# A change to a kernel

A Trainium2 kernel in raw Bass. Each change is traced through the code before it is run; then its result is given, and at the end why.

## The inputs

From the reference program:

~~~python
D_MODEL = 1024
BATCH = 1
SEQ = 512
DEPTH = 2
N_MEM = 256
EPS = 1e-6
HEAD_DIM = 128
RET_HEADS = D_MODEL // (2 * HEAD_DIM)
RET_DK = HEAD_DIM
RET_DV = HEAD_DIM
RET_CHUNK = 128
ROPE_BASE = 10000.0
HG_HEADS = D_MODEL // (2 * HEAD_DIM)
HG_DK = HEAD_DIM
HG_DV = HEAD_DIM
HG_CHUNK = 64
F_FLOOR = 1e-6
DSA_HEADS = D_MODEL // HEAD_DIM
DSA_HD = HEAD_DIM
DSA_BRANCHES = ((128, 1), (512, 4), (2048, 16))
DSA_BLOCK = 128
REL_BUCKETS = 32
REL_MAX_DIST = 2048
XA_HEADS = 4
XA_HD = D_MODEL // XA_HEADS
D_FF = ((8 * D_MODEL // 3 + 127) // 128) * 128
CONV_W = 3
N_EVEN = (DEPTH + 1) // 2
N_ODD = DEPTH // 2
EV_SIZES = (RET_HEADS * RET_DK, RET_HEADS * RET_DK, RET_HEADS * RET_DV, RET_HEADS * RET_DV,
            HG_HEADS * HG_DK, HG_HEADS * HG_DK, HG_HEADS * HG_DV, HG_HEADS * HG_DV)
EV_IN = sum(EV_SIZES)
EV_OUT = RET_HEADS * RET_DV + HG_HEADS * HG_DV
OD_IN = 3 * DSA_HEADS * DSA_HD
OD_OUT = DSA_HEADS * DSA_HD
CTX_LEN = 256
GRID_W = 64
A_GROUPS = 4
def setup_inputs(seed=0):
    out = dict(first_inputs(seed))
    for name, value in second_inputs(seed + 1).items():
        if name != "x":
            out[name + "_2"] = value
    return out
def setup_inputs(seed=0):
    import zlib
    import numpy as np
    out = dict(_drawn_inputs(seed))
    spreads = {}
    factors = {'ev_ret_norm_g': 4.965,
     'ev_hg_norm_g': 4.69,
     'od_q_norm_g': 8.0,
     'od_k_norm_g': 8.0,
     'xa_norm_g': 8.0,
     'xa_mem_norm_g': 8.0,
     'xa_q_norm_g': 8.0,
     'xa_k_norm_g': 8.0,
     'ffn_conv_b': 6.347,
     'norm_mix_w_2': 3.115,
     'norm_ffn_w_2': 3.083,
     'ab_sgu_norm_w_2': 8.0,
     'ab_sgu_b_2': 8.0,
     'ab_rel_bias_2': 8.0,
     'cd_decay_w_fwd_2': 4.219,
     'cd_decay_b_fwd_2': 22.373,
     'cd_decay_w_bwd_2': 3.999,
     'cd_decay_b_bwd_2': 22.876,
     'cd_head_norm_w_2': 8.0}
    for name, (base, spread) in spreads.items():
        noise = np.random.default_rng([zlib.crc32(name.encode()), seed]).standard_normal(out[name].shape)
        drawn = base * np.exp(spread * noise) if base else spread * noise
        out[name] = jnp.asarray(drawn.astype(out[name].dtype))
    for name, factor in factors.items():
        out[name] = (out[name] * factor).astype(out[name].dtype)
    return out
~~~

## The kernel

This version passes the check below. Parts that the changes do not touch are left out, as marked.

~~~python
from contextlib import ExitStack
import numpy as np
import concourse.bass as bass
from concourse import mybir
F32 = mybir.dt.float32
F32R = mybir.dt.float32r
I32 = mybir.dt.int32
ALU = mybir.AluOpType
ACT = mybir.ActivationFunctionType
AX = mybir.AxisListType
P = 128
D = 1024
KD = D // P
SEQ = 512
SIDE = 256
TX = SEQ // P
TS = SIDE // P
TALL = TX + TS
ALL = SEQ + SIDE
# ... lines 20 to 27 left out
KQ = 4
BANK = 512
ARENA = 20480
GRID_W = 64
N_BUCKETS = 32
WIN = 14
HEADS8 = 8
CHUNK = 64
# ... lines 36 to 54 left out
        same = (s >> (lv + 1)) == (t >> (lv + 1))
# ... lines 56 to 63 left out
    mult = ((delta >= 0) & (delta <= 128)).astype(int) + ((delta >= 0) & (delta % 4 == 0)) + (
        (delta >= 0) & (delta % 16 == 0))
# ... lines 66 to 104 left out
    plan, at = {}, 0
# ... lines 106 to 111 left out
        self.nc, self.ins, self.out = nc, ins, out
        sb = lambda n, s, dt=F32: ctx.enter_context(nc.sbuf_tensor(n, s, dt))
        base = -(-nc.sbuf_base // 32) * 32
        self.X = sb("X", [P, TALL, D])
# ... lines 116 to 148 left out
        self.ps = ctx.enter_context(nc.psum_tensor("ps", [P, 8, BANK], F32))
        self.landed = [ctx.enter_context(nc.semaphore(f"weights_landed_{i}")) for i in range(RING + ASIDE)]
        self.chunks, self.issued = [], 0
# ... lines 152 to 157 left out
        self.chunk_used, self.bank_free, self.h_ready, self.loads, self.begun = {}, {}, {}, [], []
# ... lines 159 to 174 left out
        hi, lo, home, side = self.hi, self.lo, self.home, self.side_home
# ... lines 176 to 186 left out
    def add_chunk(self, kt, cols, srcs, aside=False):
# ... lines 188 to 204 left out
        kt, cols, _ = self.chunks[i]
        s = self.slot_of[i]
        at = 2 * KD * SEQ + (s - RING) * KD * P
# ... lines 208 to 210 left out
        kt, cols, _ = self.chunks[i]
# ... lines 212 to 233 left out
        kt = self.chunks[c][0]
# ... lines 235 to 262 left out
    def wait_bank(self, pe, b):
        if b in self.bank_free:
            pe.wait_ge(*self.bank_free.pop(b))
# ... lines 266 to 286 left out
        self.k, self.engine, self.key, self.lane, self.total, self.base, self.held, self._handle = k, engine, key, lane, 0, 0, 0, None
# ... lines 288 to 294 left out
    def up(self, by):
        self.total += by
        if self.engine != "dma":
            self.k.latest[self.lane][self.engine] = (self.handle, self.total)
        return self.handle, by
# ... lines 300 to 309 left out
        engine, what = name.split(":")
# ... lines 311 to 328 left out
    def up(self, by):
        return self.shared.up(by)
class Lane:
    def __init__(self, k):
        self.k, self.bodies, self.size = k, {e: [] for e in ("pe", "act", "dve")}, 0
        self.at = {e: 0.0 for e in self.bodies}
# ... lines 335 to 342 left out
        for start, last, body, done in self.bodies[e]:
# ... lines 344 to 379 left out
    I, first = k.ins, {}
    def begin(name):
        first[name] = len(k.chunks)
# ... lines 383 to 387 left out
    def by_quarters(w, kt, ks=None):
# ... lines 389 to 392 left out
    def by_rows(w, kt, a=0, b=D):
# ... lines 394 to 418 left out
        gate, up = I["ffn_w_in"][l][:, 0:D_FF], I["ffn_w_in"][l][:, D_FF:2 * D_FF]
# ... lines 420 to 448 left out
def pipeline(k, name, n, mm, evac, end, banks=tuple(range(8)), owner=None):
    owner = owner or (lambda g: "dve" if g % 2 == 0 else "act")
    nb = len(banks)
    before = lambda g, who: sum(owner(x) == who for x in range(g))
    s_mm_done, s_dve_freed, s_act_freed, s_dve_chain, s_act_chain = stage_sems(k, name, "pe:mm_done", "dve:dve_freed", "act:act_freed", "dve:dve_chain", "act:act_chain")
    block = k.block
    bank = lambda g: k.ps[:, banks[g % nb], :]
# ... lines 456 to 497 left out
    bank = lambda g: k.ps[:, g % nx, :] if g < KD else k.ps[:, 4 + (g - KD) // 2, (g % 2) * SIDE:(g % 2 + 1) * SIDE]
# ... lines 499 to 603 left out
    k.bank_free, k.h_ready, k.normed = {}, {}, {}
    for g, group in enumerate(groups):
# ... lines 606 to 610 left out
def take(who, eng, dst, src, scale=1.0):
# ... lines 612 to 617 left out
    for dst, src in loads:
# ... lines 619 to 623 left out
def project_feature(k, name, first, cols, dst, tokens, act_fn=None, scale=None, loads=(), flow=True, lane=None,
                    banks=tuple(range(8)), hold=None, rows=None, asides=(), late=None):
# ... lines 626 to 632 left out
    before = lambda g, who: sum(owner(x) == who for x in range(g))
    nb = len(banks)
    counts = {"mm_done": len(groups), "dve_freed": before(len(groups), "dve"), "act_freed": before(len(groups), "act")}
# ... lines 636 to 676 left out
    def take_out(who, eng, i, freed):
        for g in of[i]:
            if owner(g) == who:
                x, j, (a, b) = groups[g]
                src, m = k.ps[0:width, banks[g % nb], 0:b - a], 2 * x + j
                eng.wait_ge(*s_mm_done(g + 1))
                if rows:
                    by, scales = rows
                    scales.wait(eng)
                    eng.tensor_tensor(dst(m, a, b), src, by(a, b), ALU.mult).then_inc(*freed.up(1))
                elif act_fn:
                    eng.activation(dst(m, a, b), src, act_fn).then_inc(*freed.up(1))
                else:
                    take(who, eng, dst(m, a, b), src, scale(m) if scale else 1.0).then_inc(*freed.up(1))
# ... lines 691 to 715 left out
def place(k, lane, size, pe_body, act_body, dve_body, done):
    if lane:
        lane.add(size, pe_body, act_body, dve_body, done)
        return
    @k.block.tensor
    def _(pe):
        for _ in pe_body(pe):
            pass
    @k.block.scalar
    def _(act):
        for _ in act_body(act):
            pass
    @k.block.vector
    def _(dve):
        for _ in dve_body(dve):
            pass
    done()
def project_rows(k, name, first, ncols, kt, tiles, evac, evac_on="both", y=None, loads=(), square=False, flow=True,
                 lane=None, banks=tuple(range(8))):
    nk, nt = -(-kt // KQ), len(tiles)
# ... lines 736 to 741 left out
    before = lambda g, who: sum(owner(x) == who for x in range(g))
    size = lambda q: min(KQ, kt - q * KQ)
    new_y = lambda i: y is not None and (i < nk or not once)
    nb = len(banks)
    ng = len(groups)
    counts = {"used": n, "dve_freed": before(ng, "dve"), "act_freed": before(ng, "act")}
# ... lines 748 to 757 left out
    bank = lambda g: k.ps[:, banks[g % nb], :]
# ... lines 759 to 792 left out
    def take_out(who, eng, i, link=None):
        if i % nk != nk - 1:
            return
        c = i // nk
        for x, t in enumerate(tiles):
            g = c * nt + x
            if owner(g) == who:
                eng.wait_ge(*s_used(i + 1))
                evac(who, eng, c, t, bank(g), link).then_inc(*(s_dve_freed if who == "dve" else s_act_freed).up(1))
# ... lines 802 to 844 left out
def project_token(k, name, first, ncols, dst, tiles, act_fn=None, loads=(), scaled=None, **where):
# ... lines 846 to 857 left out
    sums = k.ps[:, 0:4, :]
# ... lines 859 to 961 left out
def out_project(k, name, first, y, kt, gate=None, loads=(), early=(), flow=False, tiles=tuple(range(TX)),
                banks=tuple(range(8)), ahead=False, others=None, norm=True, turned=None):
    nk = -(-kt // KQ)
# ... lines 965 to 968 left out
    size = lambda q: min(KQ, kt - q * KQ)
# ... lines 970 to 988 left out
    bank = lambda c, t: k.ps[:, bank_of(c, t), :]
# ... lines 990 to 1153 left out
        self.bank, self.value, self.xn = bank, value, xn
# ... lines 1155 to 1161 left out
        at = lambda base: self.k.modT[self.l][:, base + kk, i:i + 1]
# ... lines 1163 to 1243 left out
def out_both(k, name, first, side_first, y, kt, gate, loads, l, which, early=()):
    nk = -(-kt // KQ)
    n = 2 * nk
    size = lambda q: min(KQ, kt - q * KQ)
# ... lines 1248 to 1262 left out
    halves, sums, rstd = k.stat[:, 16:24], k.stat[:, 0:TX], k.stat[:, 8:8 + TX]
# ... lines 1264 to 1348 left out
        act.activation(rstd, sums, ACT.Sqrt, scale=1.0 / D, bias=k.eps[:, 0:1]).then_inc(*s_root.up(1))
# ... lines 1350 to 1408 left out
    side = SideNorm(k, name, l, which, s_side_added, rows, (6, 7))
# ... lines 1410 to 1414 left out
        self.k, self.after, self.banks, self.seen = k, after, banks, []
# ... lines 1416 to 1427 left out
        ins = pe.matmul(k.ps[:, self.banks[0], :], k.ones[:], k.sum_of_squares, start=True, stop=True)
# ... lines 1429 to 1453 left out
class Memory:
    def __init__(self, k, name, side, gain, squares, total, scale, after, banks):
        self.k, self.side, self.gain, self.squares, self.total, self.scale = k, side, gain, squares, total, scale
        self.after, self.banks, self.seen = after, banks, []
# ... lines 1458 to 1467 left out
        at = kk % 2 * SIDE
# ... lines 1469 to 1485 left out
    def scalar(self, act, i):
# ... lines 1487 to 1494 left out
        if i == 4:
# ... lines 1496 to 1498 left out
            act.activation(k.token_scale[:, TX:TALL], ap(k.ps[:, self.banks[1], :], 0, [[2, TS]]), ACT.Sqrt, scale=1.0 / D,
                           bias=k.eps[:, 0:1]).then_inc(*self.s_root.up(1))
# ... lines 1501 to 1549 left out
def out_columns(k, name, first, quarters, home, gain, loads=(), flow=True):
    nk = len(quarters)
# ... lines 1552 to 1593 left out
    def _(act):
        k.join(act, "pe", "dve", "act", "pool")
        for q in range(nk):
            if q in fresh:
                src, at = quarters[q]
# ... lines 1599 to 1609 left out
    def _(dve):
        k.join(dve, "pe", "dve", "act", "pool")
        for q in range(nk):
            if q in fresh:
                src, at = quarters[q]
# ... lines 1615 to 1627 left out
    k.bank_free = {m: s_added(m + 1) for m in range(KD)}
    columns.done()
def head_norm(k, name, heads, w, dim, gain, scale_log=None, center=False, gate=None, sq=None, rr=None, ready=None,
# ... lines 1631 to 1635 left out
    per = len(heads[0])
    paired = paired and per == 2
    bank = lambda h: k.ps[:, base + h % 4, 0:w]
# ... lines 1639 to 1743 left out
def attention(k, name, units, nk, scores, table, v_of, width, out_of, bufs, end=0):
    L, Pb, PT = bufs
    sm = lambda what, u: k.stat[:, 16 + 8 * what + u % 8:17 + 8 * what + u % 8]
    nb = lambda it: -(-nk(it) // P)
# ... lines 1748 to 1750 left out
    for u, (h, it) in enumerate(units):
        tot += -(-nb(it) // 4)
        ev[u] = tot
    s_scores, s_logits, s_negmax, s_exp, s_recip, s_transposed, s_pt, s_pv, s_out = stage_sems(k, name, "pe:scores", "dve:logits", "dve:negmax", "act:exp", "dve:recip", "pe:transposed", "act:pt", "pe:pv", "dve:out")
    block = k.block
    sbank = lambda u, c: k.ps[:, 2 * (u % 2) + c, :]
# ... lines 1757 to 1760 left out
    def _(pe):
# ... lines 1762 to 1776 left out
        def do_pv(u):
            h, it = units[u]
            pe.wait_ge(*s_pt(ev[u]))
            if u >= 2:
                pe.wait_ge(*s_out(u - 1))
# ... lines 1782 to 1784 left out
            ins.then_inc(*s_pv.up(1))
# ... lines 1786 to 1793 left out
    def _(dve):
        def softmax_front(u):
            h, it = units[u]
            dve.wait_ge(*s_scores(u + 1))
            if u >= 2:
                dve.wait_ge(*s_exp(u - 1))
            w = nk(it)
            for a in range(0, w, BANK):
                b = min(w, a + BANK)
                src = sbank(u, a // BANK)[:, 0:b - a]
                tb = table(h, it, a, b) if table else None
                dst = L[:, u % 2, a:b]
                if tb is None:
                    ins = dve.tensor_copy(dst, src)
                elif len(tb.shape) == 3:
                    ins = dve.tensor_tensor(dst.rearrange("p (a b) -> p a b", b=tb.shape[2]),
                                            src.rearrange("p (a b) -> p a b", b=tb.shape[2]), tb, ALU.add)
                else:
                    ins = dve.tensor_tensor(dst, src, tb, ALU.add)
            ins.then_inc(*s_logits.up(1))
            dve.wait_ge(*s_logits(u + 1))
            dve.tensor_reduce(sm(0, u), L[:, u % 2, 0:w], AX.X, ALU.max,
                              negate=True).then_inc(*s_negmax.up(1))
        def take_out(u):
            h, it = units[u]
            r = sm(2, u)
            dve.wait_ge(*s_pv(u + 1))
            dve.reciprocal(r, sm(1, u)).then_inc(*s_recip.up(1))
            dve.wait_ge(*s_recip(u + 1))
            dve.tensor_scalar(out_of(h, it), k.ps[:, 6 + u % 2, 0:width], r, None, ALU.mult).then_inc(*s_out.up(1))
        for u in range(n + 4):
            if u < n:
                softmax_front(u)
            if u >= 4:
                take_out(u - 4)
    @block.scalar
    def _(act):
        def copy_pt(u):
            h, it = units[u]
            act.wait_ge(*s_transposed(u + 1))
            if u >= 2:
                act.wait_ge(*s_pv(u - 1))
            for c in range(0, nb(it), 4):
                m = min(4, nb(it) - c)
                act.copy(PT[:, u % 2, c:c + m, :],
                         k.ps[:, 4 + c // 4, 0:m * P].rearrange("p (a b) -> p a b", a=m)).then_inc(*s_pt.up(1))
        for u in range(n + 2):
            if u < n:
                h, it = units[u]
                act.wait_ge(*s_negmax(u + 1))
# ... lines 1844 to 1848 left out
                act.activation(Pb[:, u % 3, 0:w], L[:, u % 2, 0:w], ACT.Exp, bias=sm(0, u),
                               accum_out=sm(1, u)).then_inc(*s_exp.up(1))
            if u >= 2:
                copy_pt(u - 2)
def attention_across(k, name, units, nk, scores, table, v_of, chunks, bufs, first, ready, values, homes):
    L, Pb, PT, diag = bufs
    sm = lambda what, u: k.stat[:, 16 + 8 * what + u % 8:17 + 8 * what + u % 8]
    nb = lambda u: -(-nk(units[u][1]) // P)
    n = len(units)
    s_scores, s_logits, s_negmax, s_exp, s_recip, s_diag, s_turned, s_pt, s_pv, s_hi, s_lo = stage_sems(
        k, name, "pe:scores", "dve:logits", "dve:negmax", "act:exp", "dve:recip", "dve:diag", "pe:transposed", "act:pt",
# ... lines 1860 to 1869 stand in the diff
        k.stream(sp, first)
    @block.tensor
    def _(pe):
        def turn_tile(u):
            pe.wait_ge(*s_diag(u + 1))
            if u >= 2:
                pe.wait_ge(*s_pt(u - 1))
            else:
                k.wait_bank(pe, 2 + u)
            for c in range(nb(u)):
                ins = pe.matmul(tbank(u)[:, c * P:(c + 1) * P], Pb[:, u % 3, c * P:(c + 1) * P], diag[:, u % 2],
                                start=True, stop=True)
            ins.then_inc(*s_turned.up(1))
        def mix(u):
            h, it = units[u]
            pe.wait_ge(*s_pt(u + 1))
            for mark in values if u == 0 else ():
                pe.wait_ge(*mark)
            for c in range(chunks):
                if it == 0 and h < sets:
                    k.wait_bank(pe, obank(h, c))
            if it == 0 and h >= sets:
                pe.wait_ge(*s_lo(chunks * (h - sets + 1)))
            for c in range(chunks):
                for kt in range(nb(u)):
# ... lines 1895 to 1909 stand in the diff
                mix(u - 3)
    @block.vector
    def _(dve):
        def largest(u):
            h, it = units[u]
            dve.wait_ge(*s_scores(u + 1))
            src = sbank(u)
            if table:
                if u >= 2:
                    dve.wait_ge(*s_exp(u - 1))
                src = L[:, u % 2, 0:nk(it)]
                dve.tensor_tensor(src, sbank(u), table(h, it), ALU.add).then_inc(*s_logits.up(1))
                dve.wait_ge(*s_logits(u + 1))
            dve.tensor_reduce(sm(0, u), src, AX.X, ALU.max, negate=True).then_inc(*s_negmax.up(1))
        def weights(u):
            dve.wait_ge(*s_exp(u + 1))
            dve.reciprocal(sm(2, u), sm(1, u)).then_inc(*s_recip.up(1))
            dve.wait_ge(*s_recip(u + 1))
            if u >= 2:
                dve.wait_ge(*s_turned(u - 1))
            dve.tensor_scalar(diag[:, u % 2], k.ident, sm(2, u), None, ALU.mult).then_inc(*s_diag.up(1))
        def low(h):
            for c in range(chunks):
                m = chunks * h + c
                dve.wait_ge(*s_hi(m + 1))
                dve.tensor_tensor(k.slots[:, homes[m], 1, :], k.ps[:, obank(h, c), :],
# ... lines 1936 to 1946 left out
    def _(act):
        def copy_pt(u):
            act.wait_ge(*s_turned(u + 1))
            if u >= 2:
                act.wait_ge(*s_pv(u - 1))
            act.copy(PT[:, u % 2, 0:nb(u), :].rearrange("p a b -> p (a b)"), tbank(u)).then_inc(*s_pt.up(1))
        def high(h):
            act.wait_ge(*s_pv(TX * h + TX))
            for c in range(chunks):
                act.copy(k.slots[:, homes[chunks * h + c], 0, :], k.ps[:, obank(h, c), :]).then_inc(*s_hi.up(1))
        for u in range(n + 4):
            if u < n:
                act.wait_ge(*s_negmax(u + 1))
                if u >= 3:
                    act.wait_ge(*s_turned(u - 2))
                if u >= 8:
                    act.wait_ge(*s_recip(u - 7))
                src = L[:, u % 2, 0:nk(units[u][1])] if table else sbank(u)
                act.activation(Pb[:, u % 3, 0:nk(units[u][1])], src, ACT.Exp, bias=sm(0, u),
                               accum_out=sm(1, u)).then_inc(*s_exp.up(1))
            if u == n:
                k.hi_until(act, first + 2)
            if 2 <= u <= n + 1:
                copy_pt(u - 2)
            if u >= 7 and u % TX == 3:
# ... lines 1972 to 1999 stand in the diff
        k.stream(sp, end)
    @block.tensor
# ... lines 2002 to 2040 stand in the diff
            ins.then_inc(*s_pv.up(1))
        for u in range(n + 3):
            if u < n:
                score(u)
            if 2 <= u <= n + 1:
                turn_tiles(u - 2)
            if u >= 3:
                mix(u - 3)
# ... lines 2049 to 2066 stand in the diff
            dve.wait_ge(*s_exp(2 * u + 2))
            dve.reciprocal(sm(2, u), sm(1, u)).then_inc(*s_recip.up(1))
            dve.wait_ge(*s_recip(u + 1))
            if u >= 3:
                dve.wait_ge(*s_pv(u - 2))
# ... lines 2072 to 2129 stand in the diff
        for t in range(tiles):
            ins = pe.transpose(bank[:, t * P:(t + 1) * P], O[:, t, m * P:(m + 1) * P], k.ident)
        return ins
    pipeline(k, name, nf, mm, lambda who, e, m, bank, link: take(who, e, dst(m), bank[:, 0:tiles * P]), end)
class Arena:
    def __init__(self, k, base=None):
        self.t = k.arena[:] if base is None else base
        self.at = 0
        self.size = self.t.shape[1]
    def __call__(self, *dims):
# ... lines 2140 to 2142 left out
        assert self.at <= self.size, (self.at, self.size)
# ... lines 2144 to 2149 left out
    I = k.ins
# ... lines 2151 to 2201 left out
    k.bank_free = {}
    columns.done()
def bias_rows(k, row, picks, landed):
    s_picked, s_copied, s_stored = stage_sems(k, "od_rows", "pe:picked", "dve:copied", "dma:stored")
# ... lines 2206 to 2225 left out
        k.bank_free[b] = s_copied(1)
def rotary(k, name, tiles, table, bufs, banks=tuple(range(8))):
    cos, sin, rot = table[:, 0:SEQ], table[:, SEQ:2 * SEQ], table[:, 2 * SEQ:2 * SEQ + P]
    def mm(pe, g, bank):
        return pe.matmul(bank, rot, tiles[g], start=True, stop=True)
# ... lines 2231 to 2236 left out
def retention_core(k, q, kk, v, decay, scs, y):
    n = 4
    s_scored, s_pv, s_decayed, s_out = stage_sems(k, "ret", "pe:scores", "pe:pv", "dve:logits", "act:out")
    block = k.block
    at = lambda j: sum(SEQ - i * P for i in range(j))
    sc = lambda h, j: scs[h % 2][:, at(j):at(j) + SEQ - j * P]
    @block.tensor
    def _(pe):
        k.share("pe", 0.02)
        k.join(pe, "pe", "dve", "act", "pool")
        def score(h):
            for j in range(TX):
                k.share("pe", (h + j / TX) / 5)
                if h:
                    pe.wait_ge(*s_decayed(4 * (h - 1) + j + 1))
                pe.matmul(k.ps[:, j, 0:SEQ - j * P], kk[:, h, j * P:(j + 1) * P], q[:, h, j * P:SEQ], start=True,
                          stop=True).then_inc(*s_scored.up(1))
# ... lines 2254 to 2290 left out
def hgrn_core(k, q, key, lf, v, y, consts, bufs):
    masks, start = consts
    work, states, kdT, sc, last = bufs
# ... lines 2294 to 2297 left out
    s_exp, s_turned_out, s_out, s_scored, s_turned, s_kv, s_mixed, s_cleared = stage_sems(
# ... lines 2299 to 2310 left out
    def _(pe):
        k.share("pe", 0.1)
        k.join(pe, "pe", "dve", "act", "pool")
        def score(h):
            a = work[h % 2]
            for lv in range(4):
                k.share("pe", 0.2 * h + 0.2 + 0.02 * lv if h else 0.0)
                pe.wait_ge(*s_weighed(6 * h + (2, 3, 4, 5)[lv]))
                if h or lv >= 2:
                    pe.wait_ge(*s_marked(4 * h + lv - 1))
                left, right = (a[:, 1], a[:, 0]) if lv == 0 else (a[:, 1 + lv], a[:, 1 + lv])
                for j in range(TX):
                    c = slice(j * P, (j + 1) * P)
                    ins = pe.matmul(k.ps[:, lv % 2, c], left[:, c], right[:, c], start=True, stop=True)
                ins.then_inc(*s_scored.up(1))
# ... lines 2326 to 2414 left out
    def _(dve):
        k.join(dve, "pe", "dve", "act", "pool")
        link = Chain(dve, s_chain)
        def ages(h):
# ... lines 2419 to 2423 left out
            chunks = lambda t, n: t.rearrange("p (c n) -> p c n", n=n)
# ... lines 2425 to 2480 left out
def hgrn_gates(k, f, key):
# ... lines 2482 to 2484 left out
    s_exp, s_sig, s_ln, s_mx, s_f, s_chain = stage_sems(k, "hg_f", "act:exp", "act:sig", "act:ln", "dve:mx", "dve:f",
# ... lines 2486 to 2526 left out
        for dst, src in loads:
# ... lines 2528 to 2530 left out
def even_mixer(k, W):
    scales = Scales(k, "ev_scale", 1, (6, 7))
    rows = (lambda a, b: k.scale[:, a:b], scales)
    A, S = Arena(k), Arena(k, k.region(8, 4))
    side = k.X[:, TX:TALL, :].rearrange("p t d -> p (t d)")
# ... lines 2536 to 2538 left out
    at = A.at
# ... lines 2540 to 2543 left out
    A.at = at
# ... lines 2545 to 2566 left out
    last = k.stat[:, 40:56].rearrange("p (a b) -> p a b", a=2)
# ... lines 2568 to 2579 left out
def memory_attention(k, W, l):
    side = k.side_home = (4, 8)[l]
    A = Arena(k)
    q, mk, mv = A(KD, SEQ), A(KD, SIDE), A(TS, D)
    Pb, PT, sq, diag = A(3, SIDE), A(2, TS, P), A(4, SEQ), A(2, P)
# ... lines 2585 to 2614 left out
    units = [(h, it) for h in range(4) for it in range(TX)]
    def scores(pe, h, it, bank):
        for i in range(2):
            ins = pe.matmul(bank, q[:, 2 * h + i, it * P:(it + 1) * P], mk[:, 2 * h + i, :], start=i == 0, stop=i == 1)
        return ins
    mixed = attention_across(k, f"xa{l}", units, lambda it: SIDE, scores, None,
# ... lines 2621 to 2634 left out
def conv_ffn(k, W, l):
# ... lines 2636 to 2638 left out
    A = Arena(k)
# ... lines 2640 to 2646 left out
    end = W[f"ffn_out{l}"]
# ... lines 2648 to 2653 left out
    bank = lambda four: k.ps[:, 5 + four % 2, 0:P]
# ... lines 2655 to 2666 left out
    def _(pe):
# ... lines 2668 to 2697 left out
        for m in range(KF):
            k.wait_split(pe, chunk(m))
            w = k.split_chunk(chunk(m))
            for half, sem in ((0, s_gate), (1, s_up)):
                ahead = 2 + half
# ... lines 2703 to 2799 left out
    k.bank_free, k.h_ready = {5: s_rows(11), 6: s_rows(12), 7: s_modT(12)}, {}
# ... lines 2801 to 2812 left out
def odd_mixer(k, W):
# ... lines 2814 to 2816 left out
    A = Arena(k)
    q, kk_, v = A(KD, SEQ), A(KD, SEQ), A(TX, D)
    U, mult, L, rr2 = A(HEADS8, SEQ), A(SEQ), A(2, SEQ), A(4, SEQ)
# ... lines 2820 to 2838 left out
    head_norm(k, "odqn", [[q[:, h]] for h in range(8)], SEQ, P, lambda h, i: k.col("odq"),
              scale_log=k.eps[:, 2:3], sq=L, rr=lambda n: rr[:, 4 * n:4 * n + 4],
              ready=lambda h: q_marks[h])
# ... lines 2842 to 2847 left out
    H = Arena(k, spare)
    PT, Pb, diag = H(2, TX, P), H(3, SEQ), H(2, P)
    units = [(h, it) for h in range(8) for it in range(TX)]
    mixed = attention_across(k, "od", units, lambda it: (it + 1) * P,
# ... lines 2852 to 2914 left out
def na_rows(k, hankel):
    nb = k.ins["nbias"]
    return [(hankel[64 * b:64 * b + 64, h].rearrange("p (j c) -> p j c", j=WIN),
             bass.AP(nb.tensor, nb.offset + (h * 15 + 1 - b) * P, [[1, 64], [P, WIN], [1, GRID_W]]))
            for h in range(HEADS8) for b in range(2)]
def na_table(k, table, cmask, banks):
# ... lines 2921 to 2925 left out
    half = lambda g: table[:, g // 2, g % 2 * WIN // 2:(g % 2 + 1) * WIN // 2, :]
# ... lines 2927 to 2945 left out
def ab_mixer(k, W):
    mod_norm(k, "ab_norm", list(range(TALL)), 0, 0, W["ab_u"])
    A = Arena(k)
    y, kk_, v = A(KD, ALL), A(4, ALL), A(TALL, 512)
# ... lines 2950 to 2954 left out
    project_feature(k, "abu", W["ab_u"], 512, lambda m, a, b: uT[:, m, a:b], (0, ALL), act_fn=ACT.Gelu_apprx_tanh,
# ... lines 2956 to 2959 left out
    table, cmask, diag = A(HEADS8, WIN, GRID_W), A(GRID_W), A(3, 2, P)
    lane = Lane(k)
    low, high = (0, 1), (2, 3, 4, 5, 6, 7)
    project_feature(k, "abq", W["ab_qk"], 1024, lambda m, a, b: (q if m < 4 else kk_)[:, m % 4, a:b], (0, ALL),
                    scale=lambda m: 0.125 if m < 4 else 1.0, lane=lane, banks=high)
    project_token(k, "abv", W["ab_v"], 1, lambda i, t: v[:, t, :], list(range(TALL)), lane=lane, banks=high)
    lane.span = (0, 3)
    sgu(k, (wT, bb, tmp, junk), uT, va, low, (3, 6))
    early_loads(k, "na", [(cmask, k.ins["colmask"])] + na_rows(k, table.rearrange("p h j c -> p h (j c)")))
    lane.all_to(13)
    lane.span = (13, 19)
    na_table(k, table, cmask, low)
# ... lines 2972 to 2988 stand in the diff
def fourier(k, y, part, tab, chan, gg, ft, lane, banks):
    time = [tab[:, i * TX * SEQ:(i + 1) * TX * SEQ].rearrange("p (t n) -> p t n", t=TX) for i in range(2)]
    steps = [("time", 0), ("time", 1), ("time", 2), ("time", 3), ("channels", 0), ("time", 4), ("time", 5),
             ("channels", 1), ("time", 6), ("time", 7), ("channels", 2), ("channels", 3)]
    n = len(steps)
    done = {step: x + 1 for x, step in enumerate(steps)}
    s_group, s_out, s_lo = stage_sems(k, "dft", "pe:dft_group", "act:dft_out", "dve:dft_lo",
                                      counts={"dft_group": n, "dft_out": n + 1, "dft_lo": 1})
    bank = lambda x: k.ps[:, banks[x % 2], :]
    def multiply(pe):
        for x, (over, i) in enumerate(steps):
            if x >= 2:
                pe.wait_ge(*s_out(x - 1))
# ... lines 3002 to 3011 left out
            else:
                pe.wait_ge(*s_out(done["time", 2 * i + 1]))
# ... lines 3014 to 3017 left out
    def take_out(act):
        for x, (over, i) in enumerate(steps):
            yield x + 1 - 1e-6
            act.wait_ge(*s_group(x + 1))
            if over == "time" and i >= 4:
                act.wait_ge(*s_group(done["channels", i // 2 - 2]))
            act.copy(gg[:, i % 4] if over == "time" else y[:, i], bank(x)).then_inc(*s_out.up(1))
        yield n
        act.wait_ge(*s_out(n))
        act.copy(part[0], y).then_inc(*s_out.up(1))
    def low_parts(dve):
        yield n
        dve.wait_ge(*s_out(n + 1))
        dve.tensor_tensor(part[1], y, part[0].bitcast(F32), ALU.subtract).then_inc(*s_lo.up(1))
    def over():
        for x in (n - 2, n - 1):
            k.bank_free[banks[x % 2]] = s_out(x + 1)
    place(k, lane, n, multiply, take_out, low_parts, over)
    return part, s_lo(1)
def gla_decay(k, al, a_low, decw, tmp, span):
    groups = [(m, a, b) for m in range(4) for a, b in ((0, SEQ), (SEQ, ALL))]
# ... lines 3039 to 3047 left out
    s_neg, s_log, s_sum = stage_sems(k, "gla_ls", "dve:neg", "act:log", "dve:sum")
# ... lines 3049 to 3061 left out
    def _(act):
        k.join(act, "pe", "dve", "act", "pool")
        for m in range(4):
            act.wait_ge(*s_neg(m + 1))
            act.activation(tmp[:, m], tmp[:, m], ACT.Exp).then_inc(*s_log.up(1))
        k.share("act", 0.5)
        for m in range(4):
            act.wait_ge(*s_log(m + 1))
            act.activation(tmp[:, m], tmp[:, m], ACT.Ln, bias=k.ones[:, 0:1]).then_inc(*s_log.up(1))
# ... lines 3071 to 3091 left out
def gla_core(k, qk, cum, v, consts, bufs, entry, end):
# ... lines 3093 to 3101 left out
    s_exp, s_turned_out, s_out, s_turned, s_kv, s_scored, s_mixed = stage_sems(
# ... lines 3103 to 3171 left out
    def _(act):
# ... lines 3173 to 3187 left out
        def take_out(pair):
            act.wait_ge(*s_mixed(pair + 1))
            for h in range(2):
                act.copy(cum[:, 2 * pair + h, 0:SEQ], k.ps[:, h, :]).then_inc(*s_out.up(1))
# ... lines 3192 to 3211 left out
    def _(dve):
        k.join(dve, "pe", "dve", "act", "pool", entry=entry)
        link = Chain(dve, s_chain)
        def weigh(pair, back):
# ... lines 3216 to 3224 left out
            end = 0 if back else CHUNK - 1
# ... lines 3226 to 3228 left out
        def run(pair, back):
            x = 2 * pair + back
            end = 0 if back else CHUNK - 1
# ... lines 3232 to 3268 left out
def cd_mixer(k, W, norm):
    A = Arena(k)
# ... lines 3271 to 3300 left out
    H = Arena(k, k.scratch_sb[:])
# ... lines 3302 to 3307 left out
    ready = gla_core(k, qk, al, v, (now, later), (grown, kd, kdT, qe, ke, states, first), entry, W["mix_out1"])
# ... lines 3309 to 3317 left out
def swiglu(k, W, l, norm=None):
    tiles = list(range(TALL if l == 0 else TX))
    side = l == 0
    if not side:
        mod_norm(k, f"glu_norm{l}", tiles, l, 1, W[f"glu_in{l}"])
    A = Arena(k)
# ... lines 3324 to 3338 left out
    ahead = [k.slots[:, KD:KD + KQ, i, :] for i in range(2)]
# ... lines 3340 to 3418 left out
def final_norm(k):
    A = Arena(k)
# ... lines 3421 to 3446 left out
def build(nc, ins, out):
    with ExitStack() as ctx:
        k = Kernel(nc, ctx, ins, out)
        W = weight_plan(k)
# ... lines 3451 to 3509 left out
~~~

## The check

Each version is built for the chip and then run in the instruction-level simulator with its race detector on. The run must end, and the outputs must be finite and agree with the reference within bounds. A version can fail by a data race, a semaphore race, a deadlock, NaN or inf, wrong values, a read of memory that it has not written, or a refusal by the build. The simulator fills memory that was never written with NaN and refuses most reads of bytes that still belong to an earlier tile. The race detector takes semaphore waits and drains, with what follows from them, as order. Queue order serves between TensorE's matmuls and transposes, except in the row-tile case below; on another engine it does not order a compute instruction's write after an earlier compute instruction's read, whatever the distance. It also counts as data races, when nothing orders them, two engines on one PSUM bank and 32-partition quadrant, reads included; two matmuls from different row tiles of one tiling mode into one bank and quadrant; and two Pool instructions in which different Q7 cores both read or both write the same 16 partitions, the cores being counted from each operand's start partition. A wait on an engine's compute instruction covers its earlier compute instructions. Most reads of SBUF or PSUM bytes last written under another tensor's name are refused, padding included.

## Change 1, to the kernel above

~~~diff
--- before.py
+++ after.py
@@ -1860,10 +1860,12 @@
         "pe:pv", "act:hi", "dve:lo")
     block = k.block
     heads = n // TX
-    sbank = lambda u: k.ps[:, u % 2, 0:nk(units[u][1])]
+    ahead = 1 if chunks == 1 else 0
+    score_banks = (0, 1, 4)[0:2 + ahead]
+    sbank = lambda u: k.ps[:, score_banks[u % len(score_banks)], 0:nk(units[u][1])]
     tbank = lambda u: k.ps[:, 2 + u % 2, 0:nb(u) * P]
-    sets = 4 // chunks
-    obank = lambda h, c: 4 + chunks * (h % sets) + c
+    sets = (4 - ahead) // chunks
+    obank = lambda h, c: 4 + ahead + chunks * (h % sets) + c
     read = s_logits if table else s_exp
     @block.sync
     def _(sp):
@@ -1895,15 +1897,19 @@
                     ins = pe.matmul(k.ps[:, obank(h, c), it * P:(it + 1) * P], v_of(h, kt, c), PT[:, u % 2, kt, :],
                                     start=kt == 0, stop=kt == nb(u) - 1)
             ins.then_inc(*s_pv.up(1))
+        def score(u):
+            if u >= len(score_banks):
+                pe.wait_ge(*read(u - len(score_banks) + 1))
+            else:
+                k.wait_bank(pe, score_banks[u])
+            if u % TX == 0:
+                pe.wait_ge(*ready[units[u][0]])
+            scores(pe, *units[u], sbank(u)).then_inc(*s_scores.up(1))
+        for u in range(ahead):
+            score(u)
         for u in range(n + 3):
-            if u < n:
-                if u >= 2:
-                    pe.wait_ge(*read(u - 1))
-                else:
-                    k.wait_bank(pe, u)
-                if u % TX == 0:
-                    pe.wait_ge(*ready[units[u][0]])
-                scores(pe, *units[u], sbank(u)).then_inc(*s_scores.up(1))
+            if u + ahead < n:
+                score(u + ahead)
             if 2 <= u <= n + 1:
                 turn_tile(u - 2)
             if u >= 3:
@@ -1972,28 +1978,42 @@
                 high(u // TX - 1)
     k.bank_free, k.h_ready = {}, {}
     for b in range(2):
-        k.bank_free[b], k.bank_free[2 + b] = read(n - 1 + b), s_pt(n - 1 + b)
+        k.bank_free[2 + b] = s_pt(n - 1 + b)
+    for u in range(n - len(score_banks), n):
+        k.bank_free[score_banks[u % len(score_banks)]] = read(u + 1)
     for h in range(heads):
         for c in range(chunks):
             k.bank_free[obank(h, c)] = s_lo(chunks * h + c + 1)
     return [(k.slot(homes[m]), s_lo(m + 1)) for m in range(chunks * heads)]
-def attention_pairs(k, name, units, wide, scores, table, v_of, out_of, bufs, end=0):
+def attention_pairs(k, name, units, scores, table, v_of, out_of, bufs, end=0):
     L, Pb, PT, diag, recips = bufs
     sm = lambda what, u: k.stat[:, 16 + 16 * what + 2 * (u % 8):18 + 16 * what + 2 * (u % 8)]
     n = len(units)
-    off, w = (SEQ, ALL) if wide else (0, SIDE)
-    nb = w // P
-    turns = 2 * nb // 4
-    per = max(it for _, it in units) + 1
+    wide = [kind == "x" for kind, _, _ in units]
+    w = [ALL if x else SIDE for x in wide]
+    nb = [x // P for x in w]
+    turns = [2 * x // 4 for x in nb]
+    upto = lambda counts: [sum(counts[:u]) for u in range(n + 1)]
+    n_scores, n_logits, n_wide, n_turned, n_pt = (upto(x) for x in (
+        [3 if x else 1 for x in wide], [2 if x else 0 for x in wide], [1 if x else 0 for x in wide], turns,
+        [2 if x else 1 for x in wide]))
+    same = lambda u, back: [x for x in range(u) if wide[x] == wide[u]][-back:][0]
+    earlier = lambda u: sum(wide[x] == wide[u] for x in range(u))
+    group = [sum(units[x][0] != units[x - 1][0] for x in range(1, u + 1)) for u in range(n)]
+    last = [u == n - 1 or group[u + 1] != group[u] for u in range(n)]
+    column = [(0 if wide[u] else SIDE) + (u - group.index(group[u])) * P for u in range(n)]
+    sizes = [sum(g == x for x in group) * P for g in range(group[-1] + 1)]
+    of_turn = [(u, g) for u in range(n) for g in range(turns[u])]
     s_scores, s_side, s_logits, s_negmax, s_exp, s_recip, s_diag, s_turned, s_pt, s_ptd, s_pv, s_recips, s_out = stage_sems(
         k, name, "pe:scores", "act:side", "dve:logits", "dve:negmax", "act:exp", "dve:recip", "dve:diag", "pe:transposed",
         "act:pt", "dve:pt_dve", "pe:pv", "act:recips", "dve:out")
     block = k.block
     both = lambda x, m: x.rearrange("p (h n) -> p h n", h=2)[:, :, 0:m]
-    main = lambda u, j: k.ps[:, j, :]
-    xbanks = lambda u: k.ps[:, 2:4, 0:SIDE] if wide else k.ps[:, 2 * (u % 2):2 * (u % 2) + 2, 0:SIDE]
-    tbank = lambda u, g: k.ps[:, 4 + (turns * u + g) % 2, :]
-    copied = lambda u, g: s_ptd(u + 1) if g == 2 else s_pt(2 * u + g + 1 if wide else u + 1)
+    main = lambda j: k.ps[:, j, :]
+    xbanks = lambda u: k.ps[:, 2:4, 0:SIDE] if wide[u] else k.ps[:, 2:4, SIDE:2 * SIDE]
+    tbank = lambda u, g: k.ps[:, 4 + (n_turned[u] + g) % 2, :]
+    logits = lambda u: L[:, n_wide[u] % 2]
+    copied = lambda u, g: s_ptd(n_wide[u + 1]) if g == 2 else s_pt(n_pt[u] + g + 1)
     tile = lambda u, x: tbank(u, x // 4)[:, x % 4 * P:(x % 4 + 1) * P]
     @block.sync
     def _(sp):
@@ -2002,39 +2022,39 @@
     def _(pe):
         k.join(pe, "pe", "dve", "act", "pool")
         def score(u):
-            if wide:
+            if wide[u]:
                 for j in range(2):
-                    if u:
-                        pe.wait_ge(*s_logits(2 * u + j - 1))
-                    scores(pe, *units[u], j, main(u, j), 0, SEQ).then_inc(*s_scores.up(1))
-                if u:
-                    pe.wait_ge(*s_side(u))
-            elif u >= 2:
-                pe.wait_ge(*s_exp(2 * (u - 1)))
+                    if n_wide[u]:
+                        pe.wait_ge(*s_logits(n_logits[u] + j - 1))
+                    scores(pe, units[u], j, main(j), 0, SEQ).then_inc(*s_scores.up(1))
+                if n_wide[u]:
+                    pe.wait_ge(*s_side(n_wide[u]))
+            elif earlier(u):
+                pe.wait_ge(*s_exp(2 * same(u, 1) + 2))
             for j in range(2):
-                ins = scores(pe, *units[u], j, xbanks(u)[:, j], SEQ, ALL)
+                ins = scores(pe, units[u], j, xbanks(u)[:, j], SEQ, ALL)
             ins.then_inc(*s_scores.up(1))
         def turn_tiles(u):
-            for g in range(turns):
-                pe.wait_ge(*s_exp(2 * u + 1 + (g > 0 or not wide)))
-                if turns * u + g >= 2:
-                    pe.wait_ge(*copied(*divmod(turns * u + g - 2, turns)))
+            for g in range(turns[u]):
+                pe.wait_ge(*s_exp(2 * u + 1 + (g > 0 or not wide[u])))
+                if n_turned[u] + g >= 2:
+                    pe.wait_ge(*copied(*of_turn[n_turned[u] + g - 2]))
                 for x in range(4 * g, 4 * g + 4):
                     ins = pe.transpose(tile(u, x), Pb[:, u % 3, x * P:(x + 1) * P], k.ident)
                 ins.then_inc(*s_turned.up(1))
         def mix(u):
-            p, it = units[u]
-            pe.wait_ge(*s_pt((turns - 1 if wide else 1) * (u + 1)))
-            if wide:
-                pe.wait_ge(*s_ptd(u + 1))
+            kind, p, _ = units[u]
+            pe.wait_ge(*s_pt(n_pt[u + 1]))
+            if wide[u]:
+                pe.wait_ge(*s_ptd(n_wide[u + 1]))
             pe.wait_ge(*s_diag(u + 1))
-            if it == 0 and p:
-                pe.wait_ge(*s_out(p))
-            a = it * P
-            for kt in range(nb):
+            if group[u] >= 2 and (u == 0 or group[u - 1] != group[u]):
+                pe.wait_ge(*s_out(group[u] - 1))
+            a = column[u]
+            for kt in range(nb[u]):
                 for j in range(2):
-                    pe.matmul(k.ps[64 * j:64 * j + 64, 6, a:a + P], v_of(2 * p + j, kt), PT[:, u % 2, j * nb + kt, :],
-                              start=kt == 0, stop=kt == nb - 1)
+                    pe.matmul(k.ps[64 * j:64 * j + 64, 6, a:a + P], v_of(kind, 2 * p + j, kt), PT[:, u % 2, j * nb[u] + kt, :],
+                              start=kt == 0, stop=kt == nb[u] - 1)
             for j in range(2):
                 ins = pe.matmul(k.ps[64 * j:64 * j + 64, 7, a:a + P], k.ones[:, 0:64], diag[:, u % 3, j, :], start=True,
                                 stop=True)
@@ -2049,18 +2069,17 @@
     @block.vector
     def _(dve):
         def largest(u):
-            p, it = units[u]
-            if wide:
-                if u >= 2:
-                    dve.wait_ge(*s_exp(2 * (u - 1)))
+            if wide[u]:
+                if n_wide[u] >= 2:
+                    dve.wait_ge(*s_exp(2 * same(u, 2) + 2))
                 for j in range(2):
-                    dve.wait_ge(*s_scores(3 * u + j + 1))
-                    dve.tensor_tensor(both(L[:, u % 2], SEQ)[:, j], main(u, j), table(p, it)[:, j], ALU.add).then_inc(*s_logits.up(1))
-                dve.wait_ge(*s_logits(2 * u + 2))
-                dve.wait_ge(*s_side(u + 1))
-                src = both(L[:, u % 2], w)
+                    dve.wait_ge(*s_scores(n_scores[u] + j + 1))
+                    dve.tensor_tensor(both(logits(u), SEQ)[:, j], main(j), table(units[u])[:, j], ALU.add).then_inc(*s_logits.up(1))
+                dve.wait_ge(*s_logits(n_logits[u + 1]))
+                dve.wait_ge(*s_side(n_wide[u + 1]))
+                src = both(logits(u), ALL)
             else:
-                dve.wait_ge(*s_scores(u + 1))
+                dve.wait_ge(*s_scores(n_scores[u + 1]))
                 src = xbanks(u)
             dve.tensor_reduce(sm(0, u), src, AX.X, ALU.max, negate=True).then_inc(*s_negmax.up(1))
         def weights(u):
@@ -2072,58 +2091,62 @@
             dve.tensor_tensor(diag[:, u % 3], ap(k.ident, 0, [[0, 2], [1, P]]), ap(sm(2, u), 0, [[1, 2], [0, P]]),
                               ALU.mult).then_inc(*s_diag.up(1))
         def copy_pt(u):
-            dve.wait_ge(*s_turned(turns * (u + 1)))
+            dve.wait_ge(*s_turned(n_turned[u + 1]))
             if u >= 2:
                 dve.wait_ge(*s_pv(u - 1))
             dve.tensor_copy(PT[:, u % 2, 8:12].rearrange("p a b -> p (a b)"), tbank(u, 2)).then_inc(*s_ptd.up(1))
-        def take_out(p):
-            dve.wait_ge(*s_recips(p + 1))
-            dve.tensor_tensor(out_of(p), k.ps[:, 6, 0:per * P], recips[:, p % 2, 0:per * P],
-                              ALU.mult).then_inc(*s_out.up(1))
+        def take_out(u):
+            g = group[u]
+            a = column[group.index(g)]
+            dve.wait_ge(*s_recips(g + 1))
+            dve.tensor_tensor(out_of(units[group.index(g)], sizes[g]), k.ps[:, 6, a:a + sizes[g]],
+                              recips[:, g % 2, 0:sizes[g]], ALU.mult).then_inc(*s_out.up(1))
         for u in range(n + 4):
-            if u >= 4 and (u - 3) % per == 0:
-                take_out((u - 3) // per - 1)
+            if u >= 4 and last[u - 4]:
+                take_out(u - 4)
             if u < n:
                 largest(u)
             if 1 <= u <= n:
                 weights(u - 1)
-            if wide and 2 <= u <= n + 1:
+            if 2 <= u <= n + 1 and wide[u - 2]:
                 copy_pt(u - 2)
     @block.scalar
     def _(act):
         def copy_pt(u, g):
             if u >= 2 and g == 0:
                 act.wait_ge(*s_pv(u - 1))
-            act.wait_ge(*s_turned(turns * u + g + 1))
+            act.wait_ge(*s_turned(n_turned[u] + g + 1))
             act.copy(PT[:, u % 2, 4 * g:4 * g + 4].rearrange("p a b -> p (a b)"), tbank(u, g)).then_inc(*s_pt.up(1))
         def weights(u):
             act.wait_ge(*s_negmax(u + 1))
             if u >= 3:
-                act.wait_ge(*s_turned(turns * (u - 2)))
+                act.wait_ge(*s_turned(n_turned[u - 2]))
             if u >= 8:
                 act.wait_ge(*s_recip(u - 7))
             for j in range(2):
-                src = both(L[:, u % 2], ALL)[:, j] if wide else xbanks(u)[:, j]
-                act.activation(Pb[:, u % 3, j * w:(j + 1) * w], src, ACT.Exp, bias=sm(0, u)[:, j:j + 1],
+                src = both(logits(u), ALL)[:, j] if wide[u] else xbanks(u)[:, j]
+                act.activation(Pb[:, u % 3, j * w[u]:(j + 1) * w[u]], src, ACT.Exp, bias=sm(0, u)[:, j:j + 1],
                                accum_out=sm(1, u)[:, j:j + 1]).then_inc(*s_exp.up(1))
-        def sums(p):
-            act.wait_ge(*s_pv(per * (p + 1)))
-            if p >= 2:
-                act.wait_ge(*s_out(p - 1))
-            act.copy(recips[:, p % 2, 0:per * P], k.ps[:, 7, 0:per * P]).then_inc(*s_recips.up(1))
+        def sums(u):
+            g = group[u]
+            a = column[group.index(g)]
+            act.wait_ge(*s_pv(u + 1))
+            if g >= 2:
+                act.wait_ge(*s_out(g - 1))
+            act.copy(recips[:, g % 2, 0:sizes[g]], k.ps[:, 7, a:a + sizes[g]]).then_inc(*s_recips.up(1))
         for u in range(n + 4):
-            if u >= 4 and (u - 3) % per == 0:
-                sums((u - 3) // per - 1)
-            if wide and u < n:
-                act.wait_ge(*s_scores(3 * u + 3))
-                if u >= 2:
-                    act.wait_ge(*s_exp(2 * (u - 1)))
-                act.copy(both(L[:, u % 2], ALL)[:, :, SEQ:ALL], xbanks(u)).then_inc(*s_side.up(1))
+            if u >= 4 and last[u - 4]:
+                sums(u - 4)
+            if u < n and wide[u]:
+                act.wait_ge(*s_scores(n_scores[u + 1]))
+                if n_wide[u] >= 2:
+                    act.wait_ge(*s_exp(2 * same(u, 2) + 2))
+                act.copy(both(logits(u), ALL)[:, :, SEQ:ALL], xbanks(u)).then_inc(*s_side.up(1))
             if 2 <= u <= n + 1:
                 copy_pt(u - 2, 0)
             if 1 <= u <= n:
                 weights(u - 1)
-            if wide and 2 <= u <= n + 1:
+            if 2 <= u <= n + 1 and wide[u - 2]:
                 copy_pt(u - 2, 1)
 def turn(k, name, O, nf, tiles, dst, end=0):
     def mm(pe, m, bank):
@@ -2972,17 +2995,23 @@
     lane.end()
     H = Arena(k, k.scratch_sb[:])
     L, Pb, PT, recips = H(2, 2 * ALL), H(3, 2 * ALL), H(2, 2 * TALL, P), H(2, SEQ)
-    def scores(first):
-        def one(pe, p, it, j, bank, a, b):
-            r = slice(64 * j, 64 * j + 64)
-            return pe.matmul(bank, q[r, p, first + it * P:first + (it + 1) * P], kk_[r, p, a:b], start=True, stop=True)
-        return one
-    attention_pairs(k, "na", [(p, it) for p in range(4) for it in range(TX)], True, scores(0),
-                    lambda p, it: table[:, 2 * p:2 * p + 2, 6 - 2 * it:14 - 2 * it, :].rearrange("p h j c -> p h (j c)"),
-                    lambda h, kt: v[:, kt, h * 64:(h + 1) * 64], lambda p: q[:, p, 0:SEQ], (L, Pb, PT, diag, recips))
-    attention_pairs(k, "cx", [(p, it) for p in range(4) for it in range(TS)], False, scores(SEQ), None,
-                    lambda h, kt: v[:, TX + kt, h * 64:(h + 1) * 64], lambda p: q[:, p, SEQ:ALL], (L, Pb, PT, diag, recips),
-                    end=W["mix_out0"])
+    units = [unit for x in range(4 * TS) for unit in
+             [("x", x // 2, 2 * (x % 2)), ("x", x // 2, 2 * (x % 2) + 1), ("side", x // TS, x % TS)]]
+    place = lambda kind, it: (0 if kind == "x" else SEQ) + it * P
+    def scores(pe, unit, j, bank, a, b):
+        kind, p, it = unit
+        r = slice(64 * j, 64 * j + 64)
+        at = place(kind, it)
+        return pe.matmul(bank, q[r, p, at:at + P], kk_[r, p, a:b], start=True, stop=True)
+    def biases(unit):
+        _, p, it = unit
+        return table[:, 2 * p:2 * p + 2, 6 - 2 * it:14 - 2 * it, :].rearrange("p h j c -> p h (j c)")
+    def mixed(unit, size):
+        kind, p, it = unit
+        return q[:, p, place(kind, it):place(kind, it) + size]
+    attention_pairs(k, "na", units, scores, biases,
+                    lambda kind, h, kt: v[:, (0 if kind == "x" else TX) + kt, h * 64:(h + 1) * 64], mixed,
+                    (L, Pb, PT, diag, recips), end=W["mix_out0"])
     A.at = at
     gate, loads = gate_tables(k, A, 0, 0)
     return out_both(k, "abo", W["mix_out0"], W["mix_out0_side"], lambda kk, n: y[:, kk:kk + n, :], KD, gate, loads, 0, 1)
~~~

### Trace

1. The hunks in order.
   - `attention_across`, head: `ahead` is 1 for one chunk. Score banks become (0, 1, 4), `sets` 3, `obank` 5..7.
   - `attention_across`, PE loop: a `score` helper, one unit scored ahead.
   - `attention_across`, tail: `k.bank_free` entries for the new banks.
   - `attention_pairs`, head: wide and side units mixed in one list. New prefix counts, `group`, `column`, `sizes`; side scores move to `k.ps[:, 2:4, SIDE:2 * SIDE]`.
   - `attention_pairs`, PE: waits in `score`, `turn_tiles` and `mix`; banks 2, 3, 6, 7.
   - `attention_pairs`, DVE and ACT: `largest`, `copy_pt`, `take_out`, `sums`, side copy; L, PT, recips.
   - `ab_mixer`: two calls become one with 24 units.

2. `attention_across`, chunks 1 (n = 32 units, table present, `read` = `s_logits`). `score(0)` to `score(2)` take `k.wait_bank` on 0, 1, 4. `score(3)` waits `s_logits(1)`, the add that read bank 0 for unit 0. `score(16)` waits `s_logits(14)`, unit 13, and 13 % 3 = 16 % 3 = 1. `score(31)` waits `s_logits(29)`, unit 28, bank 1 both times. With a table ACT reads L and not the bank, so the wait covers the only reader.

3. Output banks with `sets` = 3: heads 0, 1, 2 take 5, 6, 7 with `wait_bank`. Head 3 waits `s_lo(1)`, the last read of head 0's bank; head 7 waits `s_lo(5)`, head 4's, and both take bank 6. No score bank overlaps 5..7.
   Could scoring ahead lock up? PE trip u needs `s_logits(u - 1)`, from `largest(u - 2)`, whose scores PE issued two trips ago. That closes. At the tail units 29, 30, 31 give banks 4, 0, 1 the values `read(30)`, `read(31)`, `read(32)`, the right readers.

4. `attention_across`, chunks 2: `ahead` 0, banks (0, 1), `sets` 2, `obank` from 4. `score(u)` waits `read(u - 1)`, and the tail gives `read(n - 1)` and `read(n)`. Same values as before the change.

5. `attention_pairs` indices by hand. TS is 2, so units run: 0 x p0 it0, 1 x p0 it1, 2 side p0 it0, 3 x p0 it2, 4 x p0 it3, 5 side p0 it1, and so on to 23. `group` is 0, 0, 1, 2, 2, 3, ... 15. Columns are 0, 128, 256, 0, 128, 256; sizes 256 and 128. `n_scores` starts 0, 3, 6, 7, 10; `n_pt` 0, 2, 4, 5, 7; `n_turned` 0, 3, 6, 7, 10. For group 2 `mixed` gives q columns 256..511, the two tiles of it 2 and 3. Shapes agree.

6. Does the merged schedule lock? At PE trip 5, `score(5)` needs `s_exp(6)` (ACT trip 3), `turn_tiles(3)` needs exps of unit 3 (ACT trip 4), and `mix(2)` needs `s_pt(5)` (ACT trip 4) and `s_diag(3)` (DVE trip 3). ACT trip 5 opens with `sums(1)`, needing `s_pv(2)` from PE trip 4. Everything points backwards, so no cycle shows.

7. Banks 2 and 3. Wide units write `k.ps[:, 2:4, 0:SIDE]`, side units `k.ps[:, 2:4, SIDE:2 * SIDE]`: disjoint columns, same banks, all 128 partitions. Question: what keeps PE's side score away from ACT's copy of the preceding wide unit?
   Unit 2 runs `elif earlier(u): pe.wait_ge(*s_exp(2 * same(u, 1) + 2))`. `earlier(2)` counts previous side units: 0. So `score(2)` issues its two matmuls into banks 2 and 3 with no wait of its own.
   The last PE wait on the side copies is in `score(1)`, `s_side(1)`, which is unit 0's copy. `turn_tiles(0)` comes after `score(2)` within PE trip 2, so it cannot help.
   ACT's copy for unit 1 waits `s_scores(n_scores[2])` = `s_scores(6)`, raised by the last matmul of `score(1)`, and then reads `xbanks(1)`, banks 2 and 3, columns 0..255.
   Both follow `score(1)` and nothing orders one against the other. The Trainium skill's PSUM page says two engines on one bank and quadrant at once collide even at disjoint columns, and the check counts that as a data race.

8. The next trip has it too. `score(3)` is wide and waits `s_logits(3)` and `s_logits(4)`, then `s_side(2)`: unit 1's copy. Unit 2's bank reads are DVE's `tensor_reduce` of `xbanks(2)` and ACT's two Exp activations on columns 256..511 of banks 2 and 3. PE writes columns 0..255 without waiting for `s_exp(6)`. A mid-run side unit such as 11 waits only for unit 8's exps, not the copy of unit 10. The removed code had wide units and side units in separate stages, each waiting for the last reader of those banks.

9. Banks 6 and 7. `mix(2)` is group 1, so `group[u] >= 2` is false and there is no `s_out` wait. After `s_pv(2)`, ACT's `sums(1)` reads bank 7 columns 0..255 and DVE's `take_out(1)` reads bank 6, both opening trip 5 on their engines. The marks `mix(2)` needs come from ACT trip 4 and DVE trip 3, so PE may write columns 256..383 of both banks meanwhile. `mix(3)`, group 2, waits `s_out(1)`, group 0 only; group 1's readers stay unordered. Later groups repeat this. The former code waited `s_out(p)`, all earlier groups.

10. Other places, briefly. L: `largest` waits for the exps of the wide unit two back, which shared that half; the ACT side copy does likewise. Transpose banks 4 and 5: `of_turn[n_turned[u] + g - 2]` names the previous user. `recips[:, g % 2]` waits `s_out(g - 1)`, covering group g - 2. Local `place` in `ab_mixer` hides the function, but no printed line there calls it.

11. Weighing: the values and counts of the merged list look right, and the column split protects bytes. The split does not protect banks. Steps 7 to 9 leave TensorE writes unordered against ACT and DVE reads of one bank and quadrant, for want of a wait on every schedule. The earliest is `score(2)` against the side copy of unit 1. No deadlock or refusal precedes it on the printed lines. The forecast is a data race reported as a PSUM bank conflict.

Verdict before the run: it fails with a data race (chance of passing: 4 in 100).

### Result

The version failed with a data race.

~~~text
PsumBankConflict: PSUM bank conflict (core 0): Activation READ(ps) and the earlier PE WRITE(ps) both use PSUM bank 2, partitions 0-31, and nothing orders them: the earlier instruction is PE instruction #8759 and engine Activation is only synchronized with PE instructions through #8758.
Prior Instruction I-16511 :  PE Matmult out=[dt.float32@ps_set+1280:[[4096, 128], [1, 256]]] in=[dt.float32@arena_set+6656:[[20480, 64], [1, 256]], dt.float32@arena_set+3584:[[20480, 64], [1, 128]]] start_tensor_calc=True stop_tensor_calc=True tile_size=(64, 128) tile_position=(0, 0) 
Current Instruction I-17660 : ACT TensorCopy wait:S[pe_scores]>=86 out=[dt.float32@scratch_sb_set+2048:[[12288, 128], [768, 2], [1, 256]]] in=[dt.float32@ps_set+1024:[[4096, 128], [512, 2], [1, 256]]]  update:S[act_side]++1
~~~

## Trying a fix

Step 7 found it: PE #8759 writes from ps+1280, unit 2's columns 256..511 of bank 2, while ACT's copy, waiting for 86, covers only #8758. Steps 8 and 9 name its siblings. Each bank's previous readers need waits; ACT must run `weights(u - 1)` before work needing `score(u)`.

~~~diff
--- before.py
+++ after.py
@@ -1999,5 +1999,4 @@
         [2 if x else 1 for x in wide]))
     same = lambda u, back: [x for x in range(u) if wide[x] == wide[u]][-back:][0]
-    earlier = lambda u: sum(wide[x] == wide[u] for x in range(u))
     group = [sum(units[x][0] != units[x - 1][0] for x in range(1, u + 1)) for u in range(n)]
     last = [u == n - 1 or group[u + 1] != group[u] for u in range(n)]
@@ -2028,8 +2027,6 @@
                         pe.wait_ge(*s_logits(n_logits[u] + j - 1))
                     scores(pe, units[u], j, main(j), 0, SEQ).then_inc(*s_scores.up(1))
-                if n_wide[u]:
-                    pe.wait_ge(*s_side(n_wide[u]))
-            elif earlier(u):
-                pe.wait_ge(*s_exp(2 * same(u, 1) + 2))
+            if u:
+                pe.wait_ge(*(s_side(n_wide[u]) if wide[u - 1] else s_exp(2 * u)))
             for j in range(2):
                 ins = scores(pe, units[u], j, xbanks(u)[:, j], SEQ, ALL)
@@ -2049,6 +2046,6 @@
                 pe.wait_ge(*s_ptd(n_wide[u + 1]))
             pe.wait_ge(*s_diag(u + 1))
-            if group[u] >= 2 and (u == 0 or group[u - 1] != group[u]):
-                pe.wait_ge(*s_out(group[u] - 1))
+            if group[u] and group[u - 1] != group[u]:
+                pe.wait_ge(*s_out(group[u]))
             a = column[u]
             for kt in range(nb[u]):
@@ -2138,4 +2135,6 @@
             if u >= 4 and last[u - 4]:
                 sums(u - 4)
+            if 1 <= u <= n:
+                weights(u - 1)
             if u < n and wide[u]:
                 act.wait_ge(*s_scores(n_scores[u + 1]))
@@ -2145,6 +2144,4 @@
             if 2 <= u <= n + 1:
                 copy_pt(u - 2, 0)
-            if 1 <= u <= n:
-                weights(u - 1)
             if 2 <= u <= n + 1 and wide[u - 2]:
                 copy_pt(u - 2, 1)
~~~

Each `score(u)` now waits for unit u - 1's last reader of banks 2 and 3, and each new group waits for the preceding `take_out`, which follows `sums`. The new risk is a deadlock: `score(3)` needs `s_exp(6)`. With `weights(2)` ahead of the side copy and `copy_pt(1, 0)`, it needs only `largest(2)`, one trip back. `s_out(group[u])` needs `s_pv` from the trip before. Left-out lines remain a small risk, so passing is likely. Chance of passing: 90 in 100.

The patched version passed the check.

The run confirms that both bank waits and the moved `weights(u - 1)` pass together, without deadlock; no hunk was tested alone, and the version was not run on a chip. The patch cures the fault and keeps the merged list. It gives up an overlap: a wide unit's writes to banks 2 and 3 wait for the preceding side unit's exps. The one wait on `s_out(group[u])` guards both banks 6 and 7.

## Why change 1 failed

The deciding rule is the check's: two engines on one bank and quadrant need an order. By the Trainium skill's PSUM page disjoint columns still collide, so a chip can be harmed: where the two accesses meet in time, the collision raises an error and readers mostly get wrong data. Before the change each stage held one kind of unit, and `s_side(u)` or `s_exp(2 * (u - 1))` named the bank's last reader.

The trace in hindsight. Step 7 decided it, naming the very pair.

Step 3 is false: "whose scores PE issued two trips ago". Trip u runs `score(u + 1)`, so unit u - 2 was scored in trip u - 3, three ago; the conclusion holds.

Step 6 is too broad in "Everything points backwards": in PE's trip 5, `turn_tiles(3)` at g = 2 waits `s_pt(6)`, which ACT raises in its own trip 5. That copy needs `s_pv(2)` and the g = 0 turn of unit 3, both of which PE issued before, so the conclusion of no cycle holds.

Step 9 is partly false: "so PE may write columns 256..383 of both banks meanwhile". Before `mix(2)`, `turn_tiles(3)` at g = 2 waits `s_pt(6)`, ACT's `copy_pt(3, 0)`, issued after `sums(1)`. Bank 7 is therefore ordered there, and at later groups except the last, unit 23. Bank 6 against DVE's `take_out` is unordered by the code, though the failing run stopped at another pair. The patched version closes both with `pe.wait_ge(*s_out(group[u]))`.

To carry over. When two stages are merged so that different kinds of unit share PSUM banks in disjoint columns, check that each matmul is ordered after every earlier read of the same bank and quadrant by another engine, whichever kind of unit the read served.
